# A change to a kernel

A Trainium2 kernel in raw Bass for eight cores. Each change is traced through the code before it is run; then its result is given, and at the end why.

## The inputs

From the reference program:

~~~python
D_MODEL = 1024
BATCH = 8
SEQ = 2048
DEPTH = 1
DEC_BATCH = 128
DEC_SEQ = 4
PAST_LEN = 16384
PAGE_SIZE = 128
D_MIX = D_MODEL
HEAD_DIM = 64
D_ATTN = D_MIX // 2
N_HEADS = D_ATTN // HEAD_DIM
N_KV_HEADS = 2
N_REP = N_HEADS // N_KV_HEADS
D_KV = N_KV_HEADS * HEAD_DIM
D_SSM = D_MIX - D_ATTN
SSM_GROUP = 16
N_SSM_GROUPS = D_SSM // SSM_GROUP
SSM_STATE = 64
WINDOW = 128
BLOCK = WINDOW
NUM_BUCKETS = 32
MAX_DISTANCE = 128
D_FF = 2816
D_IN = D_ATTN + 2 * D_KV + D_SSM
RMS_EPS = 1e-6
NEG_INF = -1e30
DT_MIN = 0.001
DT_MAX = 0.1
kernel_name = 'hymba_swa_sink_s5_macaron_step'
def setup_inputs(seed: int = 0) -> dict:
    key = jax.random.key(seed)
    ks = iter(jax.random.split(key, 40))
    f32 = jnp.float32
    def nrm(shape, scale):
        return jax.random.normal(next(ks), shape, f32) * scale
    w_buf = min(WINDOW, PAST_LEN)
    L, G, P, C = DEPTH, N_SSM_GROUPS, SSM_STATE, SSM_GROUP
    inp = {}
    inp['x_prompt'] = nrm((BATCH, SEQ, D_MODEL), 1.0)
    inp['x_sample'] = nrm((DEC_BATCH, DEC_SEQ, D_MODEL), 1.0)
    inp['cache_k'] = nrm((L, DEC_BATCH, w_buf, N_KV_HEADS, HEAD_DIM), 1.0)
    inp['cache_v'] = nrm((L, DEC_BATCH, w_buf, N_KV_HEADS, HEAD_DIM), 1.0)
    inp['state_ssm_re'] = nrm((L, DEC_BATCH, G, P), 0.3)
    inp['state_ssm_im'] = nrm((L, DEC_BATCH, G, P), 0.3)
    inp['rel_bias'] = nrm((NUM_BUCKETS, N_HEADS), 0.5)
    inp['ffn1_norm'] = 1.0 + nrm((L, D_MODEL), 0.01)
    inp['ffn1_w_gate'] = nrm((L, D_MODEL, D_FF), D_MODEL ** -0.5)
    inp['ffn1_w_up'] = nrm((L, D_MODEL, D_FF), D_MODEL ** -0.5)
    inp['ffn1_w_down'] = nrm((L, D_FF, D_MODEL), D_FF ** -0.5)
    inp['mix_norm'] = 1.0 + nrm((L, D_MODEL), 0.01)
    inp['w_in'] = nrm((L, D_MODEL, D_IN), D_MODEL ** -0.5)
    inp['sinks'] = nrm((L, N_HEADS), 0.5)
    inp['log_dt'] = jax.random.uniform(next(ks), (L, G), f32, math.log(DT_MIN), math.log(DT_MAX))
    inp['a_re'] = -0.5 + nrm((L, G, P), 0.01)
    inp['a_im'] = math.pi * jnp.arange(P, dtype=f32) + nrm((L, G, P), 0.01)
    inp['b_re'] = nrm((L, G, P, C), (2.0 * C) ** -0.5)
    inp['b_im'] = nrm((L, G, P, C), (2.0 * C) ** -0.5)
    inp['c_re'] = nrm((L, G, C, P), (2.0 * P) ** -0.5)
    inp['c_im'] = nrm((L, G, C, P), (2.0 * P) ** -0.5)
    inp['d_skip'] = nrm((L, D_SSM), 0.5)
    inp['w_glu'] = nrm((L, D_SSM, D_SSM), D_SSM ** -0.5)
    inp['b_glu'] = nrm((L, D_SSM), 0.01)
    inp['w_out'] = nrm((L, D_MIX, D_MODEL), D_MIX ** -0.5)
    inp['ffn2_norm'] = 1.0 + nrm((L, D_MODEL), 0.01)
    inp['ffn2_w_gate'] = nrm((L, D_MODEL, D_FF), D_MODEL ** -0.5)
    inp['ffn2_w_up'] = nrm((L, D_MODEL, D_FF), D_MODEL ** -0.5)
    inp['ffn2_w_down'] = nrm((L, D_FF, D_MODEL), D_FF ** -0.5)
    inp['final_norm'] = 1.0 + nrm((D_MODEL,), 0.01)
    return inp
~~~

## The kernel

This version passes the check below. Parts that the changes do not touch are left out, as marked.

~~~python
import contextlib
import numpy as np
import concourse.bass as bass
import concourse.mybir as mybir
from concourse.ap import AP as _AP
from concourse.bass_utils import run_bass_kernel_spmd
F32 = mybir.dt.float32
BF16 = mybir.dt.bfloat16
I32 = mybir.dt.int32
AF = mybir.ActivationFunctionType
ALU = mybir.AluOpType
NCORES = 8
D = 1024
KC = 8
DFF = 2816
NJ = 22
NJH = 11
# ... lines 18 to 22 left out
HALF = [[0, 1], [2, 3, 4]]
HBASE = [0, 1024]
HLEN = [1024, 1088]
HN = 256
NXB = 8
# ... lines 28 to 33 left out
GATE_BANK = (0, 1, 4)
UP_BANK = (2, 3, 5)
# ... lines 36 to 64 left out
    def add(self, name, step):
        sig = Sig(self.es.enter_context(self.nc.semaphore("s_" + name)), step)
        self.every.append(sig)
        return sig
    def dma(self, name):
        if name not in self.dmas:
            self.dmas[name] = self.add("d_" + name, 16)
        return self.dmas[name]
# ... lines 73 to 76 left out
    def matmul(self, *a, **k):
        return self
# ... lines 79 to 85 left out
    def wait_ge(self, sig, key):
        if self.counting:
            return
        v = sig.at[key]
        if self.upto.get(sig, 0) < v:
            self.upto[sig] = v
            self.e.wait_ge(sig.sem, v)
    def after(self, toks):
        for sig, key in toks:
            self.wait_ge(sig, key)
# ... lines 96 to 101 left out
    def pump(self, us, cap=1e9):
# ... lines 103 to 120 left out
class Mem:
# ... lines 122 to 172 left out
    def alloc(self):
# ... lines 174 to 176 left out
        self.hB = sb("hB_s", [128, KC * 1088], BF16)
# ... lines 178 to 204 left out
        self.norms = sb("norms_s", [128, 4, KC], F32)
        self.ones = sb("ones_s", [128, 128], BF16)
# ... lines 207 to 211 left out
        self.ps = [self.es.enter_context(nc.psum_tensor("ps%d" % i, [128, 512], F32))[:] for i in range(6)]
        y = self.es.enter_context(nc.psum_tensor("psy", [128, 1024], F32))
        self.att = y[:, :].rearrange("p (h d r q) -> p h d r q", h=2, d=2, r=4)
        self.ps.append(y[:, 0:512])
        self.ps.append(y[:, 512:1024])
        self.psY = y[:, :].rearrange("p (l n) -> p l n", l=4)
        self.sg = [self.sgt[:, 0:512], self.sgt[:, 512:1024]]
        self.pT = [self.sgt[:, 256 * i:256 * i + 256].bitcast(BF16) for i in range(4)]
        self.rt = [self.rtt[:, 0:512], self.rtt[:, 512:1024]]
# ... lines 221 to 224 left out
        self.ux = [m[:, 1088 * (i + 1):1088 * (i + 1) + 1024].rearrange("p (a n) -> p a n", a=4) for i in range(4)]
        self.kvbuf = self.yS[0][:, 0:1024].bitcast(F32)
        self.q = m[:, 5440:9792].rearrange("p (r t) -> p r t", r=4)
        self.kT = m[:, 9792:11904]
        self.vtok = m[:, 11904:14080].rearrange("p (b n) -> p b n", n=128)
# ... lines 230 to 235 stand in the diff
        self.wkv = k3(at[:, 2048:4096])
        self.wq = [k3(at[:, 4096:5120]), k3(at[:, 5120:6144]), k3(self.wm[:, 0:1024]), k3(self.wm[:, 1024:2048])]
        self.wglu = self.wm[:, :].rearrange("p (k n) -> p k n", k=4)
        v2 = lambda ap: ap.rearrange("p (r n) -> p r n", r=2)
        self.tab, self.Pb, self.Qb, self.Tb, self.Xb, self.gt, self.wo_own = [], [], [], [], [], [], []
        for half in range(2):
            w = self.hf[half]
            wf = w[:, 0:5120].bitcast(F32)
            self.tab.append([v2(wf[:, 0:512]), v2(wf[:, 512:1024])])
            self.Pb.append(v2(wf[:, 1024:1536]))
            self.Qb.append(v2(wf[:, 1536:2048]))
            self.Tb.append(v2(wf[:, 2048:2560]))
            self.Xb.append([v2(w[:, 5120 + 520 * i:5120 + 520 * i + 520]) for i in range(5)] + [v2(self.xbx[:, 520 * i:520 * i + 520]) for i in range(NXB - 5)])
            self.gt.append(w[:, 0:4096].bitcast(F32).rearrange("p (o n) -> p o n", o=4))
            self.wo_own.append([w[:, (7 - c) * HLEN[half]:(7 - c) * HLEN[half] + 1024] for c in range(4)])
        wB = self.hB[:, 5640:7688].bitcast(F32)
# ... lines 252 to 256 left out
        S = self.hB[:, :].bitcast(F32)
# ... lines 258 to 261 left out
        R = self.R = self.mix[:, :].bitcast(F32)
# ... lines 263 to 272 left out
        self.kc = R[:, 5984:6240].bitcast(BF16).rearrange("p (k t n) -> p k t n", k=4, t=4)
# ... lines 274 to 293 left out
    def hs(self, kc, ti):
        hf = 0 if ti < 2 else 1
        t0, n = TT[ti]
        return self.h3[hf][:, kc, t0 - HBASE[hf]:t0 - HBASE[hf] + n]
    def as_(self, jj, ti):
        hf = 0 if ti < 2 else 1
        t0, n = TT[ti]
        return self.a3[:, jj, t0 - HBASE[hf]:t0 - HBASE[hf] + n]
    def xpart(self, ap, ti, k0, nk, o=0, n=None):
        t0, nt = TT[ti]
        n = nt if n is None else n
        return ap[:, KC * t0 + k0 * nt:KC * t0 + (k0 + nk) * nt].rearrange("p (k n) -> p k n", k=nk)[:, :, o:o + n]
    def xs(self, kc, ti, o=0, n=None):
        return self.xpart(self.xT[:, :], ti, kc, 1, o, n)[:, 0, :]
    def weight(self, buf, n):
        if buf[0] == 'ring':
            return self.wf[buf[1]][:, 0:n]
        if buf[0] == 'spare':
            return self.wm[:, 0:n]
        return self.mix[:, 1408 * buf[1]:1408 * buf[1] + n]
# ... lines 314 to 316 left out
            return d["wgu%d" % (item[1] + 1)][item[2]].rearrange("p g k n -> p (g k n)"), 2048
        return d["wd%d" % (item[1] + 1)][item[2], item[3]].rearrange("p j n -> p (j n)"), NJH * 128
NORM_ST = (0, 2, 3, 5)
def xtok(S, st, kc, ti, o=0):
    if st == 0:
# ... lines 322 to 328 stand in the diff
        self.pace = pace
        self.steps = []
        self.bank = [[] for _ in range(8)]
        self.sg = [[], []]
        self.rt = [[], []]
# ... lines 334 to 338 left out
        for f, half in ((0, 0), (0, 1), (1, 0), (1, 1)):
            for h in range(2):
                self.items += [('gu', f, h * NJH + jj) for jj in range(NJH)]
# ... lines 342 to 344 left out
        self.ready = []
# ... lines 346 to 351 left out
        self.h_done = None
# ... lines 353 to 357 left out
    def add(self, *step):
        self.steps.append(step)
    def wload(self, after=()):
        if self.nxt < len(self.items):
            m, i = self.nxt, self.ring_next % 3
            self.nxt += 1
            self.ring_next += 1
            self.add('wload', m, ('ring', i), self.items[m], list(self.ring[i]) + list(after))
            self.ready.append((('ring', i), (self.S.dma('wf%d' % i), m)))
    def wload_spare(self, after):
        m = self.nxt
        self.nxt += 1
        self.add('wload', m, ('spare',), self.items[m], list(after))
        self.ready.append((('spare',), (self.S.dma('spare'), m)))
    def wload_own(self, c):
        self.add('wload', 'own%d' % c, ('mix', c), ('d', 1, 1, c), [self.mixed_end])
        self.w_own[c] = (('mix', c), (self.S.dma('wl%d' % c), 'own%d' % c))
    def wfree(self, buf, tok):
        if buf[0] == 'spare':
            self.wm = [[tok], [tok]]
            return
        self.ring[buf[1]] = [tok]
        self.wload()
    def load_x(self, ti, k0, nk, after=()):
        self.add('x', ti, k0, nk, list(after))
# ... lines 383 to 394 stand in the diff
        rb = (ti + (o > 0)) % 2
        if split:
            self.add('mp', gi, ti, bank, o, n, rb, self.bank[bank], self.rt[rb])
            self.bank[bank] = self.rt[rb] = [(S.ln, (gi, ti, o))]
            yield None
            yield None
        self.add('ms', gi, ti, bank, o, n, rb, self.bank[bank], self.rt[rb], split)
        self.bank[bank] = [(S.ln, (gi, ti, o))]
        yield None
        for kc in range(KC):
            self.add('row', gi, ti, kc, o, n, rb)
            self.rt[rb] = [(S.row, (gi, ti, kc, o))]
            yield 0.15 + 0.6 * n / 512.0
    def norm_first_b(self):
        for ti in HALF[1]:
            for kc in range(KC):
                self.square(0, kc, ti)
                yield 0.7 * TT[ti][1] / 512.0
        for i, ti in enumerate(HALF[1]):
            yield from self.norm_fin(0, ti, 6 + i % 2)
    def final_gen(self, half):
        for i, ti in enumerate(HALF[half]):
            yield None
            yield from self.final_tile(ti, 6 + i % 2, split=True)
    def final_tile(self, ti, bank, o=0, n=None, split=False):
        n = TT[ti][1] if n is None else n
        kc = 0
        for c in self.norm_fin(3, ti, bank, o, n, split):
            if c is not None:
# ... lines 424 to 427 left out
    def ffn(self, f, half, pre=None, last=False):
        S = self.S
        tiles = HALF[half]
        cnt = 0
        for h in range(2):
            order = [[(jj, ti)] for jj in range(NJH) for ti in tiles]
# ... lines 434 to 451 stand in the diff
                n = TT[ti][1]
                if sets is not None and idx < len(sets):
                    bk = sets[idx]
                else:
                    bk = [cnt % 2]
                    cnt += 1
                parts = []
                for (jj, ti), s in zip(grp, bk):
                    key = (f, half, h, jj, ti)
                    parts.append((key, s, wts[jj], self.bank[GATE_BANK[s]], self.bank[UP_BANK[s]], self.sg[s % 2]))
# ... lines 462 to 468 stand in the diff
                    if left[key[3]] == 0:
                        self.wfree(wt[0], self.h_done)
                for _ in grp:
                    yield 'g', h, 16 * n / 2400.0 + 0.04
            if h == 1:
                self.hfree[half] = [self.h_done]
# ... lines 475 to 479 left out
            nb = 4 if h == 1 or pre is not None or last else 2
            st = 1 + h + 3 * f
            for c in range(KC):
                wt = self.ready.pop(0)
                for ti in tiles:
                    self.down(f, half, h, c, ti, wt, cnt % nb)
                    cnt += 1
                    for a in pend:
                        self.square(*a)
                    pend = [(1 if f == 0 else 3, c, ti)] if h == 1 else []
                    yield 'd', h, NJH * TT[ti][1] / 2400.0 + 0.03
                self.a_done = (S.down, (st, c, tiles[-1], 0))
                self.wfree(wt[0], self.a_done)
            for a in pend:
                self.square(*a)
    def down(self, f, half, h, c, ti, wt, b, o=0, n=None):
        n = TT[ti][1] if n is None else n
        st = 1 + h + 3 * f
        key = (st, c, ti, o)
        self.add('down', key, (f, half, h), wt, b, n, self.bank[b])
        self.bank[b] = [(self.S.res, key)]
    def down_last(self):
        chunks = [self.w_own[c] if c < NOWN else self.ready.pop(0) for c in range(KC)]
        cnt = 0
        fin = None
        for k, (ti, o, n) in enumerate(((2, 0, 384), (3, 0, 384), (4, 0, 192), (4, 192, 128))):
            pend = []
            for c in range(KC):
                self.down(1, 1, 1, c, ti, chunks[c], cnt % 4, o, n)
                cnt += 1
                for a in pend:
                    self.square(*a)
                pend = [(3, c, ti, 'act', o, n)]
                if fin is not None:
                    fin.pump(NJH * n / 2400.0)
                yield 'd', 1, NJH * n / 2400.0
            for a in pend:
                self.square(*a)
            if fin is not None:
                fin.drain()
            fin = Stream(self.final_tile(ti, 4 + k % 2, o, n, k < 2), 1.0)
        fin.drain()
    def main(self):
        S = self.S
        self.add('start')
# ... lines 525 to 546 stand in the diff
            if self.slot_no < 4:
                continue
            if not setup.done:
                setup.pump(us)
            if self.tabs_on and not tabs.done:
                tp_slots += 1
                if tp_slots > 4:
                    tabs.pump(us)
            if setup.done and tabs.done:
                nrm.pump(us)
# ... lines 557 to 559 left out
        self.mixed(0, self.ffn(0, 1))
        self.mixed(1, self.ffn(1, 0))
        fin = Stream(self.final_gen(0), 0.2)
        for n, (st, h, us) in enumerate(self.ffn(1, 1, last=True)):
            self.slot_no += 1
            if n >= 4:
                fin.pump(us)
            if 68 <= n < 100 and n % 4 == 0:
                self.add('copy', (n - 68) // 4, [self.h_done])
# ... lines 569 to 571 left out
    def mixed(self, half, main):
# ... lines 573 to 580 left out
        for st, h, us in main:
            self.slot_no += 1
            if (st, h) != stage:
                if stage == ('g', 0):
                    inp.drain()
                    for _ in samp:
                        pass
# ... lines 588 to 599 left out
                stage = (st, h)
                n = 0
            n += 1
            if stage == ('g', 0):
                if n == NJH * len(HALF[1 - half]) - 5:
                    self.no_y = True
                if not inp.done:
                    if n == 10:
                        inp.drain()
                    else:
                        inp.pump(us)
# ... lines 611 to 624 left out
        S = self.S
# ... lines 626 to 639 left out
        S = self.S
# ... lines 641 to 650 left out
    def inproj(self, half):
        S = self.S
        tiles = HALF[half]
# ... lines 654 to 660 left out
        for i, ti in enumerate(tiles[:2]):
# ... lines 662 to 670 left out
        for _ in gs[0]:
# ... lines 672 to 687 left out
        for i, ti in enumerate(tiles):
# ... lines 689 to 706 left out
        for ti in tiles:
# ... lines 708 to 723 left out
    def attention(self, half):
        S = self.S
# ... lines 726 to 736 left out
        first = 8 * half
# ... lines 738 to 750 left out
        self.sg = [list(pt[0]), list(pt[1])]
# ... lines 752 to 769 left out
        S = self.S
# ... lines 771 to 858 left out
        S = self.S
# ... lines 860 to 865 left out
        self.bank[6] = self.bank[7] = [(S.gel, (half, kt))]
        self.rt = [[(S.gel, (half, kt))], [(S.gel, (half, kt))]]
    def ssm_sample(self):
        S = self.S
# ... lines 870 to 874 left out
        self.bank[6] = [(S.supd, 0)]
# ... lines 876 to 881 left out
        self.bank[7] = [(S.sgel, 3)]
        self.rt[0] = [(S.sgel, 3)]
        self.samp_live = False
    def mix_tail(self, half):
        S = self.S
        tiles = HALF[half]
# ... lines 888 to 894 left out
        for ti in tiles:
# ... lines 896 to 906 left out
        def wload(c, i):
            self.add('wo', half, c, ('wm', i), list(self.wm[i]))
            wts[c] = (('wm', i), (S.dma("wom%d" % i), (half, c)))
# ... lines 910 to 934 left out
        for i, ti in enumerate(tiles):
# ... lines 936 to 943 left out
    def sample_attention(self):
        S = self.S
# ... lines 946 to 954 left out
        self.sg = [[(S.ssv, 0)], [(S.ssv, 0)]]
        self.bank[5] = [(S.sden, 0)]
        yield None
        self.add('s_att')
        self.rt[0] = [(S.satt, 0)]
        self.bank[4] = [(S.satt, 0)]
        yield None
class Program:
# ... lines 963 to 966 left out
        self.S = Signals(self.nc, self.es)
# ... lines 968 to 992 left out
    def tensor(self, en):
        S, m, e = self.S, self.m, en.e
        ps = m.ps
        for step in self.plan.steps:
            kind, a = step[0], step[1:]
            if kind == 'mp':
                gi, ti, bank, o, n, rb, had, _ = a
                en.wait_ge(S.const, 'eps')
                en.after(had)
                for kc in range(KC):
                    g = 32 * (kc % 4)
                    en.wait_ge(*sqtok(S, gi, kc, ti, o))
                    mm = e.matmul(ps[bank][g:g + 32, :n], m.ones[:, 0:32], m.hs(kc, ti)[:, o:o + n], start=kc < 4, stop=kc >= 4,
                                  skip_group_check=True)
                mm.then_inc(*S.mp((gi, ti, o)))
            elif kind == 'ms' and a[-1]:
                gi, ti, bank, o, n, rb, _, _, _ = a
                hl = m.rt[rb].bitcast(BF16)
                en.wait_ge(S.mhi, (gi, ti, o))
                en.wait_ge(S.mlo, (gi, ti, o))
                e.matmul(ps[bank][:, :n], m.ones[:], hl[:, 0:n], start=True, stop=False)
                e.matmul(ps[bank][:, :n], m.ones[:], hl[:, 512:512 + n], start=False, stop=True).then_inc(*S.ms((gi, ti, o)))
            elif kind == 'ms':
                gi, ti, bank, o, n, rb, had, _, _ = a
                en.wait_ge(S.const, 'eps')
                en.after(had)
                for kc in range(KC):
# ... lines 1020 to 1027 stand in the diff
                for u, kc in order:
                    for key, s, (buf, t_w), g_had, u_had, _ in parts:
                        f, half, h, jj, ti = key
                        n = TT[ti][1]
                        b = UP_BANK[s] if u else GATE_BANK[s]
# ... lines 1033 to 1041 stand in the diff
                key, (f, half, h), (buf, t_w), b, n, had = a
                st, c, ti, o = key
                en.wait_ge(*t_w)
                en.after(had)
                w3 = m.weight(buf, NJH * 128).rearrange("p (j n) -> p j n", j=NJH)
                for jj in range(NJH):
                    en.wait_ge(S.prod, (f, half, h, jj, ti))
                    mm = e.matmul(ps[b][:, :n], w3[:, jj, :], m.as_(jj, ti)[:, o:o + n], start=jj == 0, stop=jj == NJH - 1)
                mm.then_inc(*S.down(key))
            elif kind == 'proj':
# ... lines 1052 to 1057 left out
                for kc in range(KC):
                    en.wait_ge(S.row, (1, ti, kc, 0))
                    mm = e.matmul(ps[b][:, :n], w[:, kc, :], m.hs(kc, ti), start=kc == 0, stop=kc == KC - 1)
                mm.then_inc(*S.proj(key))
            elif kind == 'vproj':
# ... lines 1063 to 1068 left out
                for kc in range(KC):
                    en.wait_ge(S.row, (1, BLK_TILE[blk], kc, 0))
                    mm = e.matmul(ps[b][0:n, c0:256], m.h3[half][:, kc, l0:l0 + n], m.wkv[:, kc, c0:256], start=kc == 0, stop=kc == KC - 1)
                mm.then_inc(*S.vproj(blk))
            elif kind == 'score':
# ... lines 1074 to 1098 left out
                if s == 0:
# ... lines 1100 to 1102 left out
                    for c, g in corners:
                        mm = scored(c, g, 128 * (n - 1) + 64 if c else 128 * n, c, 256)
                        if c == corners[-1][0]:
                            mm.then_inc(*S.score((n, s, g)))
                else:
                    for c, g in corners:
                        mm = scored(c, g, 128 * n + 64 * c, 1, 0)
                        if c == 1:
                            mm.then_inc(*S.score((n, s, g)))
            elif kind == 'pv':
# ... lines 1113 to 1120 left out
                for h in range(2) if n else (1,):
                    for den in range(2):
                        for g in range(2):
                            gs = slice(64 * g, 64 * g + 64)
                            mm = e.matmul(ps[6 + h][gs, 256 * den:256 * den + 256], m.ones1[:, :] if den else m.vtok[:, n - 1 + h, gs],
                                          m.pT[2 * h + g][:, 0:256], start=den == 0, stop=n == 0, skip_group_check=True)
                for den in range(2):
                    for h in range(2) if n else (0,):
                        hs = slice(64 * h, 64 * h + 64)
                        for g in range(2):
                            gs = slice(64 * g, 64 * g + 64)
                            mm = e.matmul(ps[6 + h][gs, 256 * den:256 * den + 256], m.ones1[hs, :] if den else m.vtok[hs, n - h, gs],
                                          m.pT[g][hs, 256:512], start=n == 0 and den == 0, stop=True, skip_group_check=True)
                mm.then_inc(*S.pv(n))
            elif kind == 'z':
# ... lines 1136 to 1140 left out
                for r in range(2):
                    mm = e.matmul(ps[4 + pr % 2][:, HN * r:HN * r + HN], m.BzU[:, kt, pl, r, :], m.ux[kt][:, pl, :],
                                  start=r == 0, stop=True, skip_group_check=True)
                mm.then_inc(*S.z((half, pr)))
            elif kind == 'y':
# ... lines 1146 to 1150 left out
                for l in range(4):
                    for r in range(2):
                        for pl in range(4):
                            pr = 4 * kt + pl
                            mm = e.matmul(m.psY[32 * pl:32 * pl + 32, l, :], m.CpR[:, pr, l, r, :], m.Xb[half][pr % NXB][:, r, 0:HN],
                                          start=l % 2 == 0 and r == 0, stop=False, skip_group_check=True)
                mm.then_inc(*S.y((half, kt, 'x')))
                for l in range(4):
                    for pl in range(4):
                        mm = e.matmul(m.psY[32 * pl:32 * pl + 32, l, :], m.Kin[:, kt, pl, l, :], m.ux[kt][:, pl, :],
                                      start=False, stop=True, skip_group_check=True)
                mm.then_inc(*S.y((half, kt, 'y')))
            elif kind == 's_z':
# ... lines 1164 to 1167 left out
                for kt in range(4):
                    for pl in range(4):
                        for r in range(2):
                            o = 128 * kt + 32 * pl + 16 * r
                            mm = e.matmul(ps[6][:, o:o + 16], m.BzU[:, kt, pl, r, :], m.uxs[:, kt, pl, :],
                                          start=o == 0, stop=True, skip_group_check=True)
                mm.then_inc(*S.sz(0))
            elif kind == 's_y':
# ... lines 1176 to 1186 left out
                for l in range(4):
                    for pl in range(4):
                        mm = e.matmul(ys[32 * pl:32 * pl + 32, kt, l, :], m.Kin[:, kt, pl, l, :], m.uxs[:, kt, pl, :],
                                      start=False, stop=True, skip_group_check=True)
                if kt == 3:
                    mm.then_inc(*S.sy(0))
            elif kind == 's_sc':
# ... lines 1194 to 1197 left out
                for g in range(2):
# ... lines 1199 to 1201 left out
                    for b in range(16):
                        mm = e.matmul(ps[4 + g][:, 16 * b:16 * b + 16], m.cKT[gs, b, :], m.q[gs, :, 1024 + 4 * b:1028 + 4 * b],
                                      start=False, stop=b == 15)
                    mm.then_inc(*S.ssc(('c', g)))
# ... lines 1206 to 1214 left out
            elif kind == 's_pv':
# ... lines 1216 to 1221 left out
                for g in range(2):
# ... lines 1223 to 1227 left out
                    mm = e.matmul(ps[5][gs, 0:256], m.ones1[:, :], m.pT[g][:, 0:256], start=False, stop=True)
                mm.then_inc(*S.ssv(0))
            elif kind == 'glu':
# ... lines 1231 to 1236 left out
                for oc in range(4):
                    en.after(had[oc])
                    for kt in range(4):
                        mm = e.matmul(ps[4 + oc][:, :n], m.wglu[:, kt, oc * 128:(oc + 1) * 128], m.yS[kt][:, l0:l0 + n], start=kt == 0, stop=kt == 3)
                    mm.then_inc(*S.glu((half, ti, oc)))
            elif kind == 'outp':
                key, half, (buf, t_w), b, had = a
                _, c, ti, _ = key
                l0, n = TT[ti][0] - HBASE[half], TT[ti][1]
                w = m.wo_own[half][buf[1]] if buf[0] == 'own' else m.wm[:, 1024 * buf[1]:1024 * buf[1] + 1024]
                w3 = w.rearrange("p (k n) -> p k n", k=8)
                en.wait_ge(*t_w)
# ... lines 1249 to 1254 left out
                for i in range(8):
# ... lines 1256 to 1258 left out
                    mm = e.matmul(ps[b][:, :n], w3[:, i, :], rhs, start=i == 0, stop=i == 7)
                mm.then_inc(*S.outp(key))
            elif kind == 'setup':
# ... lines 1262 to 1266 left out
                elif label in ('kin_pe0', 'kin_pe1', 'kin_pe2', 'kin_pe3'):
# ... lines 1268 to 1271 left out
                    for tau in range(4):
                        for r in range(2):
                            for pl in range(4):
                                mm = e.matmul(kp[32 * pl:32 * pl + 32, 4 * kt + tau, :], m.BLm[:, 4 * kt + pl, tau, r, :, :].rearrange("p g c -> p (g c)"),
                                              m.C0m[:, 4 * kt + pl, r, :, :].rearrange("p g c -> p (g c)"), start=r == 0, stop=r == 1)
                    mm.then_inc(*S.kin(kt))
    def scalar(self, en):
        S, m, e = self.S, self.m, en.e
        ps = m.ps
        for step in self.plan.steps:
            kind, a = step[0], step[1:]
            if kind == 'start':
                en.wait_ge(S.const, 'eps')
                e.activation(out=m.rtt[:, 0:1], in_=m.epst[:, 0:1], func=AF.Ln).then_inc(*S.warm(0))
            elif kind == 'sq':
                gi, kc, ti, eng, o, n, had = a
                if eng != 'act':
                    continue
                en.wait_ge(*xtok(S, NORM_ST[gi], kc, ti, o))
                en.after(had)
                e.activation(out=m.hs(kc, ti)[:, o:o + n], in_=m.xs(kc, ti, o, n), func=AF.Square).then_inc(*S.sqa((gi, kc, ti, o)))
            elif kind == 'mp':
                gi, ti, bank, o, n, rb, _, rt_had = a
# ... lines 1295 to 1301 stand in the diff
                if not split:
                    en.after(rt_had)
                e.activation(out=rt[:, :n], in_=ps[bank][:, :n], func=AF.Ln, bias=m.epst[:, 0:1], scale=32.0 if split else 1.0).then_inc(*S.ln((gi, ti, o)))
                en.wait_ge(S.ln, (gi, ti, o))
                e.activation(out=rt[:, :n], in_=rt[:, :n], func=AF.Exp, scale=-0.5).then_inc(*S.rstd((gi, ti, o)))
# ... lines 1307 to 1312 stand in the diff
            elif kind == 'proj':
                key, b, _ = a
                half, what, i, ti = key
                n = TT[ti][1]
                l0 = TT[ti][0] - HBASE[half]
# ... lines 1318 to 1339 left out
            elif kind == 'den':
                n, _ = a
                en.wait_ge(S.den, n)
                e.activation(out=m.rt[0], in_=m.rt[0], func=AF.Ln).then_inc(*S.lnd(n))
                en.wait_ge(S.lnd, n)
                e.activation(out=m.rt[0], in_=m.rt[0], func=AF.Exp, scale=-1.0).then_inc(*S.rden(n))
# ... lines 1346 to 1354 left out
            elif kind == 's_y':
                kt, _, rt_had = a
                if kt < 3:
                    continue
# ... lines 1359 to 1365 left out
            elif kind == 's_sc':
                _, sg_had = a
                for g in range(2):
                    en.wait_ge(S.ssc, ('c', g))
                    en.after(sg_had)
                    e.activation(out=m.pT[g][:, 0:256], in_=ps[4 + g][:, 0:256], func=AF.Exp).then_inc(*S.ssx(('c', g)))
            elif kind == 's_sn':
                _, sg_had = a
                for g in range(2):
                    en.wait_ge(S.ssc, ('n', g))
                    en.after(sg_had)
                    e.activation(out=m.pT[2 + g][0:64, 0:256].rearrange("p (b r t) -> p r b t", b=16, r=4),
                                 in_=ps[6 + g][0:64, 0:256].rearrange("p (r b t) -> p r b t", r=4, b=16), func=AF.Exp).then_inc(*S.ssx(('n', g)))
            elif kind == 's_pv':
                rt = m.rt[0]
                en.wait_ge(S.sden, 0)
                e.activation(out=rt[:, 0:256], in_=rt[:, 0:256], func=AF.Ln).then_inc(*S.slnd(0))
                en.wait_ge(S.slnd, 0)
                e.activation(out=rt[:, 0:256], in_=rt[:, 0:256], func=AF.Exp, scale=-1.0).then_inc(*S.srden(0))
            elif kind == 'glu':
                half, ti, _, g_had = a
# ... lines 1387 to 1441 left out
    def vector(self, en):
        S, m, e = self.S, self.m, en.e
        ps = m.ps
        mul, add, sub = ALU.mult, ALU.add, ALU.subtract
        setup = self.setup_dve(en)
        for step in self.plan.steps:
            kind, a = step[0], step[1:]
            if kind == 'start':
                e.memset(m.ones[:], 1.0 / D).then_inc(*S.const('ones'))
                e.memset(m.epst[:], EPS).then_inc(*S.const('eps'))
            elif kind == 'setup_dve':
                next(setup)
            elif kind == 'sq':
                gi, kc, ti, eng, o, n, had = a
                if eng != 'dve':
                    continue
                x = m.xs(kc, ti, o, n)
                en.wait_ge(*xtok(S, NORM_ST[gi], kc, ti, o))
                en.after(had)
                e.tensor_tensor(out=m.hs(kc, ti)[:, o:o + n], in0=x, in1=x, op=mul).then_inc(*S.sqd((gi, kc, ti, o)))
            elif kind == 'mp':
                gi, ti, bank, o, n, rb, _, _ = a
                hl = m.rt[rb].bitcast(BF16)
                en.wait_ge(S.mhi, (gi, ti, o))
                e.tensor_tensor(out=hl[:, 512:512 + n], in0=ps[bank][:, :n], in1=hl[:, 0:n], op=sub).then_inc(*S.mlo((gi, ti, o)))
            elif kind == 'row':
                gi, ti, kc, o, n, rb = a
                x = m.xs(kc, ti, o, n)
                en.wait_ge(S.rstd, (gi, ti, o))
                en.wait_ge(S.dma('norm'), 0)
# ... lines 1472 to 1481 stand in the diff
            elif kind == 'down':
                key, _, _, b, n, _ = a
                st, c, ti, o = key
                x = m.xs(c, ti, o, n)
                en.wait_ge(S.down, key)
                en.wait_ge(*xtok(S, st - 1, c, ti))
                e.scalar_tensor_tensor(out=x, in0=ps[b][:, :n], scalar=0.5, in1=x, op0=mul, op1=add).then_inc(*S.res(key))
            elif kind == 'outp':
# ... lines 1490 to 1492 left out
                x = m.xs(c, ti)
                en.wait_ge(S.outp, key)
                en.wait_ge(*xtok(S, 2, c, ti))
# ... lines 1496 to 1509 left out
            elif kind == 'den':
                n, rt_had = a
                rt = m.rt[0].rearrange("p (h r q) -> p h r q", h=2, r=4)
# ... lines 1513 to 1515 left out
                e.tensor_tensor(out=rt, in0=m.att[:, :, 1], in1=m.ES[:].unsqueeze(1).unsqueeze(3).to_broadcast([128, 2, 4, 64]), op=add).then_inc(*S.den(n))
            elif kind == 'att':
                half, n = a
                q0 = n * 128 - HBASE[half]
                rt = m.rt[0].rearrange("p (h r q) -> p h r q", h=2, r=4)
                en.wait_ge(S.rden, n)
                e.tensor_tensor(out=m.q[:, :, q0:q0 + 128].rearrange("p r (h q) -> p h r q", h=2), in0=m.att[:, :, 0], in1=rt, op=mul).then_inc(*S.attn(n))
# ... lines 1523 to 1647 left out
            elif kind == 's_att':
                v4 = lambda ap: ap.rearrange("p (b r t) -> p b r t", b=16, r=4)
                en.wait_ge(S.srden, 0)
                e.tensor_tensor(out=m.q[:, :, 1024:1088].rearrange("p r (b t) -> p b r t", t=4), in0=v4(ps[4][:, 0:256]),
                                in1=v4(m.rt[0][:, 0:256]), op=mul).then_inc(*S.satt(0))
# ... lines 1653 to 1659 left out
    def setup_dve(self, en):
        S, m, e = self.S, self.m, en.e
        mul, add, sub = ALU.mult, ALU.add, ALU.subtract
        at = [0]
        def done(ins, key=None):
# ... lines 1665 to 1670 left out
        def tt(o, x, y, op, key=None):
# ... lines 1672 to 1679 left out
        def stt(o, x, s, y, op0, op1, key=None):
            chained()
            done(e.scalar_tensor_tensor(out=o, in0=x, scalar=s, in1=y, op0=op0, op1=op1), key)
        def cp(o, x, key=None):
            chained()
            done(e.tensor_copy(out=o, in_=x), key)
        def fill(o, v, key=None):
            chained()
            done(e.memset(o, v), key)
        def cmul(o_r, o_i, a_r, a_i, b_r, b_i, t1, t2, c, first=None):
# ... lines 1690 to 1867 left out
        w1, w2, w3, w4 = [m.R[:, 512 + 256 * i:768 + 256 * i].rearrange("p (a c) -> p a c", a=16) for i in range(4)]
# ... lines 1869 to 1872 left out
        for tau in range(4):
# ... lines 1874 to 1879 left out
            if tau < 3:
                yield from cmul(w3, w4, bc(pm['L1r']), bc(pm['L1i']), cur_r, cur_i, w1, w2, c)
                cp(cur_r, w3)
                yield None, c
                cp(cur_i, w4)
# ... lines 1885 to 1895 left out
    def gpsimd(self, en):
        S, m, e = self.S, self.m, en.e
        d = m.dram
        for step in self.plan.steps:
            kind, a = step[0], step[1:]
            if kind == 'wload':
                key, buf, item, had = a
                src, n = m.wslice(item)
                sig = S.dma({'ring': 'wf%d', 'spare': 'spare%.0s', 'mix': 'wl%d'}[buf[0]] % buf[-1])
                en.after(had)
                e.dma_start(out=m.weight(buf, n), in_=src).then_inc(*sig(key))
# ... lines 1907 to 1933 left out
                e.memset(m.CpR[:], 0.0).then_inc(*S.clear('cpr'))
                e.memset(m.Kin[:], 0.0).then_inc(*S.clear('kin'))
                e.memset(m.C0m, 0.0).then_inc(*S.clear('c0'))
            elif kind == 'setup':
                if a[0] == 'blm_clear':
# ... lines 1939 to 1944 stand in the diff
                en.wait_ge(S.setd, 'phi')
                e.tensor_tensor(out=m.p16, in0=m.j16, in1=m.phi2[:], op=ALU.mult).then_inc(*S.phase('turn'))
            elif kind == 'phase':
                it, = a
                en.wait_ge(S.phase, 'j')
# ... lines 1950 to 1954 left out
    def sync(self, en):
        S, m, e = self.S, self.m, en.e
        d = m.dram
        outs = []
        for step in self.plan.steps:
            kind, a = step[0], step[1:]
            if kind == 'start':
                e.dma_start(out=m.norms[:], in_=d["norms"]).then_inc(*S.dma('norm')(0))
# ... lines 1963 to 2066 left out
            elif kind == 'y_out':
                ti, o, n, k0 = a
                sig = S.dma('y%d%d' % (ti, o))
                en.wait_ge(S.row, (3, ti, k0 + 1, o))
# ... lines 2071 to 2076 left out
def _layout(inputs):
    f32 = np.float32
    xp = np.asarray(inputs["x_prompt"], f32)
    xs = np.asarray(inputs["x_sample"], f32)
    shared = {}
    norms = np.stack([inputs["ffn1_norm"][0], inputs["mix_norm"][0], inputs["ffn2_norm"][0], inputs["final_norm"]], 0)
    shared["norms"] = np.ascontiguousarray(np.asarray(norms, f32).reshape(4, KC, 128).transpose(2, 0, 1))
    for f, pre in ((1, "ffn1"), (2, "ffn2")):
# ... lines 2085 to 2178 left out
~~~

## The check

Each version is built for the chip and then run in the instruction-level simulator with its race detector on. The run must end, and the outputs must be finite and agree with the reference within bounds. A version can fail by a data race, a semaphore race, a deadlock, NaN or inf, wrong values, a read of memory that it has not written, or a refusal by the build. The simulator fills memory that was never written with NaN and refuses most reads of bytes that still belong to an earlier tile.

## Change 1, to the kernel above

~~~diff
--- before.py
+++ after.py
@@ -230,6 +230,7 @@
         self.hf = [self.hA[:, :], self.hB[:, :]]
         self.h3 = [self.hA[:, :].rearrange("p (k t) -> p k t", k=KC), self.hB[:, :].rearrange("p (k t) -> p k t", k=KC)]
         self.a3 = self.aT[:, :].rearrange("p (j t) -> p j t", j=NJH)
+        self.raw = self.hB[:, 0:8192].rearrange("p (i k t) -> p i k t", i=2, k=KC)
         at = self.aT[:, 5 * 1088:5 * 1088 + 6144]
         k3 = lambda ap: ap.rearrange("p (k n) -> p k n", k=KC)
         self.wu = [k3(self.wm[:, 0:1024]), k3(self.wm[:, 1024:2048]), k3(at[:, 0:1024]), k3(at[:, 1024:2048])]
@@ -322,7 +323,7 @@
         return S.dma("x%d%d" % (ti, kc // 2 * 2 if ti == 0 else kc // 4 * 4)), 0
     return S.res, (st, kc, ti, o if st == 5 else 0)
 def sqtok(S, gi, kc, ti, o=0):
-    return (S.sqd if gi == 0 and ti < 2 and kc % 2 else S.sqa), (gi, kc, ti, o)
+    return (S.sqd if gi == 0 and ti < 2 and kc % 4 == 3 else S.sqa), (gi, kc, ti, o)
 class Plan:
     def __init__(self, S, pace):
         self.S = S
@@ -383,12 +384,58 @@
         return self.S.dma("x%d%d" % (ti, k0)), 0
     def square(self, gi, kc, ti, eng='act', o=0, n=None):
         self.add('sq', gi, kc, ti, eng, o, TT[ti][1] if n is None else n, list(self.hfree[0 if ti < 2 else 1]))
-    def squares_now(self, ti):
-        for kc in range(KC):
-            self.square(0, kc, ti, 'dve' if kc % 2 else 'act')
-    def norm_now(self, gi, ti, bank):
-        for _ in self.norm_fin(gi, ti, bank):
-            pass
+    def raw_rows(self, ti, kcs):
+        for kc in kcs:
+            self.add('raw', ti, kc)
+        for kc in kcs:
+            self.square(0, kc, ti, 'dve' if kc % 4 == 3 else 'act')
+    def norm_rows(self, ti, kcs):
+        for kc in kcs:
+            self.add('row', 0, ti, kc, 0, 512, ti)
+            self.rt[ti].append((self.S.row, (0, ti, kc, 0)))
+    def raw_pair(self, grp, sets, sums=None):
+        S = self.S
+        parts = []
+        for (jj, ti), s in zip(grp, sets):
+            key = (0, 0, 0, jj, ti)
+            parts.append((key, s, self.first_w[jj], self.bank[GATE_BANK[s]], self.bank[UP_BANK[s]], self.sg[s % 2]))
+            self.bank[GATE_BANK[s]] = [(S.prod, ('gate', key))]
+            self.bank[UP_BANK[s]] = [(S.prod, key)]
+            self.sg[s % 2] = [(S.prod, key)]
+            self.rt[ti].append((S.prod, ('up', key)))
+        if sums is None:
+            self.add('pair', parts, True, True)
+        elif len(parts) > 1:
+            ti, bank = sums
+            self.add('pair_mm', parts, True, True)
+            self.add('ms', 0, ti, bank, 0, 512, ti, self.bank[bank], (), False)
+            self.bank[bank] = [(S.ln, (0, ti, 0))]
+            self.add('pair', parts, True, False)
+        else:
+            ti, bank = sums
+            self.add('first', parts, ti, bank, self.bank[bank])
+            self.add('ms0', 0, ti, bank, 0, 512, ti, (), (), False)
+            self.bank[bank] = [(S.ln, (0, ti, 0))]
+            self.add('pair', parts, True, False)
+        self.h_done = (S.up, parts[-1][0])
+    def first_pairs(self):
+        S = self.S
+        self.first_w = [self.ready.pop(0) for _ in range(3)]
+        for p in range(4):
+            self.raw_rows(0, (2 * p, 2 * p + 1))
+        self.raw_pair([(0, 0)], (0,), (0, 6))
+        self.norm_rows(0, range(4))
+        self.raw_pair([(1, 0)], (1,))
+        self.norm_rows(0, range(4, 8))
+        self.raw_rows(1, range(4))
+        self.raw_pair([(2, 0)], (2,))
+        self.raw_rows(1, range(4, 8))
+        self.raw_pair([(0, 1), (1, 1)], (0, 1), (1, 7))
+        for jj in range(2):
+            self.wfree(self.first_w[jj][0], (S.up, (0, 0, 0, jj, 1)))
+        self.raw_pair([(2, 1)], (2,))
+        self.wfree(self.first_w[2][0], (S.up, (0, 0, 0, 2, 1)))
+        self.norm_rows(1, range(8))
     def norm_fin(self, gi, ti, bank, o=0, n=None, split=False):
         S = self.S
         n = TT[ti][1] if n is None else n
@@ -434,18 +481,17 @@
             sets = None
             if h == 0:
                 head = [[(0, tiles[0]), (1, tiles[0])]]
+                head += [[(jj, ti)] for ti in tiles[1:] for jj in range(2)]
+                sets = [(0, 1), (2,)]
                 if pre is None:
-                    head += [[(jj, ti)] for ti in tiles[1:] for jj in range(2)]
-                    sets = [(0, 1), (2,)]
+                    order = head + order[sum(len(g) for g in head):]
                 else:
-                    head += [[(2, 0)], [(0, 1), (1, 1)], [(2, 1)]]
-                    sets = [(0, 1), (2,), (0, 1), (2,)]
-                order = head + order[sum(len(g) for g in head):]
+                    pre()
+                    order = order[6:]
+                    sets = None
             left = {jj: len(tiles) for jj in range(NJH)}
             wts = {}
             for idx, grp in enumerate(order):
-                if pre is not None and h == 0 and idx in pre:
-                    pre[idx]()
                 for jj, ti in grp:
                     if jj not in wts:
                         wts[jj] = self.ready.pop(0)
@@ -462,7 +508,7 @@
                     self.bank[GATE_BANK[s]] = [(S.silu, key)]
                     self.bank[UP_BANK[s]] = [(S.prod, key)]
                     self.sg[s % 2] = [(S.prod, key)]
-                self.add('pair', parts)
+                self.add('pair', parts, False, True)
                 for key, s, wt, _, _, _ in parts:
                     self.h_done = (S.up, key)
                     left[key[3]] -= 1
@@ -525,22 +571,19 @@
         tx = [self.load_x(0, 2 * p, 2) for p in range(4)]
         self.wload()
         self.wload([tx[1]])
+        self.wload([tx[3]])
         for p in range(2):
-            self.load_x(1, 4 * p, 4, [tx[3], self.ready[0][1]])
-        self.wload([xtok(S, 0, 0, 1)])
-        self.wload_spare([xtok(S, 0, 4, 1)])
+            self.load_x(1, 4 * p, 4, [tx[3], self.ready[1][1]])
+        self.wload_spare([xtok(S, 0, 0, 1)])
         self.add('hold', [xtok(S, 0, 4, 1)])
         self.add('setup_in')
         sgen = self.setup_gen()
-        self.squares_now(0)
-        self.norm_now(0, 0, 6)
-        self.squares_now(1)
         xrest = [(ti, k0, 4) for ti in (2, 3, 4) for k0 in (0, 4)]
         setup = Stream(sgen, 0.75)
         tabs = Stream(self.tabs_gen(), 0.5)
         nrm = Stream(self.norm_first_b(), 0.8)
         tp_slots = 0
-        for st, h, us in self.ffn(0, 0, pre={1: lambda: self.norm_now(0, 1, 7)}):
+        for st, h, us in self.ffn(0, 0, pre=self.first_pairs):
             self.slot_no += 1
             if self.slot_no >= 40 and self.slot_no % 3 == 0 and xrest:
                 self.load_x(*xrest.pop(0), [self.h_done])
@@ -1020,8 +1063,28 @@
                     en.wait_ge(*sqtok(S, gi, kc, ti, o))
                     mm = e.matmul(ps[bank][:, :n], m.ones[:], m.hs(kc, ti)[:, o:o + n], start=kc == 0, stop=kc == KC - 1)
                 mm.then_inc(*S.ms((gi, ti, o)))
-            elif kind == 'pair':
-                parts, = a
+            elif kind == 'first':
+                parts, ti, bank, had = a
+                (key, s, (buf, t_w), g_had, u_had, _), = parts
+                w4 = m.weight(buf, 2048).rearrange("p (g k n) -> p g k n", g=2, k=KC)
+                en.wait_ge(S.const, 'eps')
+                en.wait_ge(*t_w)
+                en.after(g_had)
+                en.after(u_had)
+                en.after(had)
+                for kc in range(KC):
+                    en.wait_ge(S.row, ('raw', ti, kc))
+                    for u, b in ((0, GATE_BANK[s]), (1, UP_BANK[s])):
+                        mm = e.matmul(ps[b], w4[:, u, kc, :], m.raw[:, ti, kc, :], start=kc == 0, stop=kc == KC - 1)
+                        if kc == KC - 1:
+                            mm.then_inc(*(S.up if u else S.gate)(key))
+                    en.wait_ge(*sqtok(S, 0, kc, ti))
+                    mm = e.matmul(ps[bank], m.ones[:], m.hs(kc, ti), start=kc == 0, stop=kc == KC - 1)
+                mm.then_inc(*S.ms((0, ti, 0)))
+            elif kind in ('pair', 'pair_mm'):
+                parts, raw, here = a
+                if not here:
+                    continue
                 order = [(0, kc) for kc in range(KC)] + [(1, kc) for kc in range(KC)]
                 if len(parts) > 1:
                     order.sort(key=lambda x: x[1])
@@ -1033,9 +1096,12 @@
                         if kc == 0:
                             en.wait_ge(*t_w)
                             en.after(u_had if u else g_had)
-                        en.wait_ge(S.row, (2 if f else 0, ti, kc, 0))
+                        if raw:
+                            en.wait_ge(S.row, ('raw', ti, kc))
+                        else:
+                            en.wait_ge(S.row, (2 if f else 0, ti, kc, 0))
                         w4 = m.weight(buf, 2048).rearrange("p (g k n) -> p g k n", g=2, k=KC)
-                        mm = e.matmul(ps[b][:, :n], w4[:, u, kc, :], m.hs(kc, ti), start=kc == 0, stop=kc == KC - 1)
+                        mm = e.matmul(ps[b][:, :n], w4[:, u, kc, :], m.raw[:, ti, kc, :] if raw else m.hs(kc, ti), start=kc == 0, stop=kc == KC - 1)
                         if kc == KC - 1:
                             mm.then_inc(*(S.up if u else S.gate)(key))
             elif kind == 'down':
@@ -1295,7 +1361,7 @@
                 en.wait_ge(S.mp, (gi, ti, o))
                 en.after(rt_had)
                 e.activation(out=m.rt[rb].bitcast(BF16)[:, 0:n], in_=ps[bank][:, :n], func=AF.Copy).then_inc(*S.mhi((gi, ti, o)))
-            elif kind == 'ms':
+            elif kind in ('ms', 'ms0'):
                 gi, ti, bank, o, n, rb, _, rt_had, split = a
                 rt = m.rt[rb]
                 en.wait_ge(S.ms, (gi, ti, o))
@@ -1307,6 +1373,10 @@
             elif kind == 'pair':
                 for key, s, _, _, _, sg_had in a[0]:
                     n = TT[key[4]][1]
+                    if a[1]:
+                        en.wait_ge(S.prod, ('gate', key))
+                        e.activation(out=m.sg[s % 2], in_=m.sg[s % 2], func=AF.Silu).then_inc(*S.silu(key))
+                        continue
                     en.wait_ge(S.gate, key)
                     en.after(sg_had)
                     e.activation(out=m.sg[s % 2][:, :n], in_=ps[GATE_BANK[s]][:, :n], func=AF.Silu).then_inc(*S.silu(key))
@@ -1472,10 +1542,26 @@
                 en.wait_ge(*xtok(S, NORM_ST[gi], kc, ti, o))
                 e.scalar_tensor_tensor(out=x if gi == 3 else m.hs(kc, ti)[:, o:o + n], in0=x, scalar=m.norms[:, gi, kc:kc + 1],
                                        in1=m.rt[rb][:, :n], op0=mul, op1=mul).then_inc(*S.row((gi, ti, kc, o)))
+            elif kind == 'raw':
+                ti, kc = a
+                en.wait_ge(S.dma('norm'), 0)
+                en.wait_ge(*xtok(S, 0, kc, ti))
+                e.tensor_scalar(out=m.raw[:, ti, kc, :], in0=m.xs(kc, ti), scalar1=m.norms[:, 0, kc:kc + 1], scalar2=None,
+                                op0=mul).then_inc(*S.row(('raw', ti, kc)))
             elif kind == 'pair':
+                for key, s, _, _, _, sg_had in a[0] if a[1] else ():
+                    ti = key[4]
+                    en.wait_ge(S.rstd, (0, ti, 0))
+                    en.wait_ge(S.gate, key)
+                    en.after(sg_had)
+                    e.tensor_tensor(out=m.sg[s % 2], in0=ps[GATE_BANK[s]], in1=m.rt[ti], op=mul).then_inc(*S.prod(('gate', key)))
+                    en.wait_ge(S.up, key)
+                    e.tensor_tensor(out=ps[UP_BANK[s]], in0=ps[UP_BANK[s]], in1=m.rt[ti], op=mul).then_inc(*S.prod(('up', key)))
                 for key, s, _, _, _, _ in a[0]:
                     jj, ti = key[3:]
                     n = TT[ti][1]
+                    if a[1]:
+                        en.wait_ge(S.prod, ('up', key))
                     en.wait_ge(S.silu, key)
                     en.wait_ge(S.up, key)
                     e.tensor_tensor(out=m.as_(jj, ti), in0=ps[UP_BANK[s]][:, :n], in1=m.sg[s % 2][:, :n], op=mul).then_inc(*S.prod(key))
@@ -1939,6 +2025,7 @@
                     en.wait_ge(S.setd, 'bz')
                     e.memset(m.BLm, 0.0).then_inc(*S.clear('blm'))
             elif kind == 'phase_first':
+                en.wait_ge(S.up, (0, 0, 0, 2, 1))
                 e.iota(m.jota, pattern=[[1, HN]], base=0, channel_multiplier=0).then_inc(*S.phase('j'))
                 e.iota(m.j16, pattern=[[0, 16]], base=HN, channel_multiplier=0).then_inc(*S.phase('h'))
                 en.wait_ge(S.phase, 'h')
~~~

### Trace

1. The hunks in diff order:
 - `self.raw`: a bf16 view of `hB[:, 0:8192]`, indices (tile, kc, token).
 - `sqtok`: for tiles 0 and 1 only kc 3 and 7 go to `sqd`.
 - `raw_rows`, `norm_rows`, `raw_pair`, `first_pairs` replace `squares_now` and `norm_now`. They touch banks 0-7, `sg`, `rt`, the ring, and signals such as `row`, `prod`, `up`, `gate` and `ln`.
 - `ffn`: `pre()` emits the first six pairs, then `order[6:]`.
 - `main`: the third ring load moves ahead of the tile 1 loads.
 - PE: new `first`; `pair`/`pair_mm` take flags `raw`, `here`.
 - ScalarE: `ms0`, and an in-place Silu.
 - VectorE: `raw`, plus gate and up scaling.
 - GpSimd: `phase_first` waits for `(S.up, (0,0,0,2,1))`.

2. Shape of `raw`: 2 × 8 × 512 = 8192 columns, and `hB` has 8 × 1088 = 8704. It aliases memory and adds no bytes. `HLEN[0]` is 1024 for tiles 0 and 1, so n is 512 for both, and the unsliced `ps[b]`, `m.sg[...]`, `m.rt[ti]` all match [128, 512].

3. Are the squares issued where they are awaited? `raw_rows` uses `'dve' if kc % 4 == 3 else 'act'`. `sqtok` takes `sqd` under `gi == 0 and ti < 2 and kc % 4 == 3`. These are the same set, {3, 7}. Tiles 2-4 keep `'act'` and `sqa`.

4. Weights. Ring loads 0, 1, 2 go to buffers 0, 1, 2, and item 3 goes to the spare. `ready[1]` exists when tile 1 is loaded because three entries were appended. `first_w` pops items 0-2. `wfree` of buffer 0 reloads at `ring_next % 3 = 0`, then 1, then 2, as items 4, 5, 6. The reload tokens are `up(0,0,0,jj,1)`. In the two-part pair the order sorted by kc ends with gate kc 7 before up kc 7, and the skill states that matmuls complete in program order, so the token covers both reads. Then `order[6:]` starts at jj = 3, whose next `ready` entry is the spare with item 3. The order agrees.

5. First pair on PE. `first` writes gate bank 0, up bank 2 and sum bank 6, three different banks with their own `start` at kc 0. Does interleaving disturb accumulation? The Trainium skill's page on PSUM limits a zero region to its own 2 KiB bank, so the three open groups are independent. Gate and up are incremented on kc 7, `ms` on the last sum. `ms0` is matched only by ScalarE, so PE does not make a second sum; the following `pair` has `here` False and PE skips it.

6. First pair on VectorE. It waits `rstd(0,0,0)`, `gate`, then writes `sg[0] = ps[0] * rt[0]`; waits `up`, then writes `ps[2]` in place. Operand legality: each takes one PSUM input and one SBUF input, and the PSUM output is fp32, a four-byte write. ScalarE waits `('gate', key)` and applies Silu in place. VectorE then waits `('up', key)` and `silu` before multiplying. The same-engine read of `ps[2]` therefore has its wait. The value is silu(rstd · Wg(x·norm)) · rstd · Wu(x·norm); rstd is per token and comes out of the linear product, so the formula holds.

7. Bank reuse. (1,0) uses set 1: banks 1, 3. (2,0) uses set 2: banks 4, 5 and `sg[0]`, which waits `prod` of (0,0). Then (0,1),(1,1) use sets 0, 1 with `g_had = prod('gate', ...)` and `u_had = prod(key)`. The gate token follows VectorE's only read of the gate bank, and ScalarE reads `sg` instead. The up token follows the final multiply. (2,1) waits for (2,0) in the same way. Later ordinary pairs read those tokens from `self.bank` and `self.sg`.

8. Can the order cycle? VectorE: raw tile 0, pair (0,0), rows 0-3, pair (1,0), rows 4-7, raw tile 1 kc 0-3, pair (2,0), raw kc 4-7, pair (0,1)+(1,1), pair (2,1), rows of tile 1. PE: `first`, (1,0), (2,0), `pair_mm`, tile 1 sum into bank 7, (2,1). ScalarE: squares 0, Ln/Exp, Silu (0,0), Silu (1,0), squares 1 kc 0-2, Silu (2,0), squares 4-6, Ln/Exp 1, Silu (0,1), (1,1), (2,1). VectorE's tile 1 products wait `rstd(0,1,0)`; that waits the bank 7 sum, which waits squares that precede it on ScalarE and kc 7 on VectorE before that pair. PE reaches that sum after `pair_mm`, whose needs are raw rows and earlier products. `pair` is added after `ms`, so ScalarE makes rstd before it waits for the gate products. No cycle remains.

9. Counters. `row` is raised only by VectorE, in its program order, with distinct keys `('raw', ti, kc)` and `(0, ti, kc, 0)`. `prod` runs gate, up, gate, up, prod, prod for the double pair, again only VectorE. `up` and `gate` remain PE only. No other engine joins these signals in the printed code.

10. `rt` lifetime. `rt[0]` and `rt[1]` are fresh for tiles 0 and 1, so `rt_had = ()` skips no earlier user other than ScalarE's own `warm` write to column 0 of `rtt`; Ln overwrites that column, but only behind its wait for `ms`, which PE raises after waiting for ScalarE's squares, issued after `warm`. The lists gain every row and `('up', key)`; the up read comes after the gate read, so a later `norm_fin` that takes `self.rt[rb]` waits for all readers. The first later row rebinds the list, so a captured list does not grow a future token.

11. `hs` lifetime. Rows overwrite squares in `hA`. Each row waits `rstd`, which waits `ms`, after PE has read all eight squares. Raw matmuls read `hB`, not `hA`, so rows of tile 0 may run beside pair (1,0).

12. Does setup write `hB` while raw is still read? This is the riskiest place: `S`, `wB` and `hf[1]` all alias it. `setup.pump` starts at `slot_no` 4, and `pre()` yields no slot, so the streamed setup steps follow all six pairs in the plan. VectorE's setup is behind its multiply for (2,1), which waited `up(0,0,0,2,1)`, PE's last raw matmul. GpSimd has its own wait for that event at the item 6 load, which stands ahead of `phase_first`; the added wait in `phase_first` repeats it, and `Lane.wait_ge` drops the repeat. `blm_clear` waits `setd`, thus VectorE. The targets of `setup_in` and the address of `C0m` with its clearing step are left out, so no printed line shows an early write there.

13. Does the GpSimd wait hang? Loads 4-6 stand earlier on that queue and wait for earlier or the same PE events; the first pairs need only items 0-2, loaded before. PE reaches `up(2,1)` without anything behind `phase_first`.

14. Remaining pairs: jj = 3 to 10 wait `row(0, ti, kc, 0)`, provided for both tiles by `norm_rows`. `down` waits ordinary `prod` keys, raised also in the raw path. Slots in this phase are 16 + 16 + 22 + 16 = 70, and the six late x loads fall at 42 to 57, so all are issued.

15. Weighing: orders, banks and values close. The riskiest new access is `raw` in `hB` against setup scratch, closed by VectorE's `en.wait_ge(S.up, key)` and by GpSimd's wait for `(S.up, (0, 0, 0, 2, 1))`, first made at the item 6 load. The unprinted early setup writes leave a possible race as the main doubt. The forecast is a pass.

Verdict before the run: it passes the check (chance of passing: 80 in 100).

### Result

The version passed the check. It also gave the right result on a Trainium2 chip.

## Why change 1 passed

A near version deadlocked:

~~~text
DeadlockException: Deadlock detected!
simulate(): machine quiescent with 5 timeline(s) still parked — deadlock:
  Core 0: DVE waits for ACT, ACT waits for DVE.
  Core 0: DVE is stuck at I-11593 (EventSemaphore, just before kernel.py:1553): s_rstd (Sem108) is 1 and must be >= 2. ACT I-10000 (Activation, kernel.py:1368) would add 1, but comes 7 instructions after I-9993, where ACT is stuck; 19 more instructions would add to it.
[cut]
~~~

From that version to this one:

~~~diff
--- before.py
+++ after.py
@@ -406,4 +406,10 @@
         if sums is None:
             self.add('pair', parts, True, True)
+        elif len(parts) > 1:
+            ti, bank = sums
+            self.add('pair_mm', parts, True, True)
+            self.add('ms', 0, ti, bank, 0, 512, ti, self.bank[bank], (), False)
+            self.bank[bank] = [(S.ln, (0, ti, 0))]
+            self.add('pair', parts, True, False)
         else:
             ti, bank = sums
@@ -425,9 +431,7 @@
         self.raw_pair([(2, 0)], (2,))
         self.raw_rows(1, range(4, 8))
-        self.raw_pair([(0, 1), (1, 1)], (0, 1))
+        self.raw_pair([(0, 1), (1, 1)], (0, 1), (1, 7))
         for jj in range(2):
             self.wfree(self.first_w[jj][0], (S.up, (0, 0, 0, jj, 1)))
-        self.add('ms', 0, 1, 7, 0, 512, 1, self.bank[7], (), False)
-        self.bank[7] = [(S.ln, (0, 1, 0))]
         self.raw_pair([(2, 1)], (2,))
         self.wfree(self.first_w[2][0], (S.up, (0, 0, 0, 2, 1)))
@@ -1078,5 +1082,5 @@
                     mm = e.matmul(ps[bank], m.ones[:], m.hs(kc, ti), start=kc == 0, stop=kc == KC - 1)
                 mm.then_inc(*S.ms((0, ti, 0)))
-            elif kind == 'pair':
+            elif kind in ('pair', 'pair_mm'):
                 parts, raw, here = a
                 if not here:
~~~

The easiest place to break is the double pair (0,1),(1,1), which mixes two engines' orders. VectorE first waits `en.wait_ge(S.rstd, (0, ti, 0))` with ti = 1, then writes the product that raises `('gate', key)`. ScalarE waits `en.wait_ge(S.prod, ('gate', key))` before its in-place Silu, and it also makes that rstd in its `ms` step.

The near version put `'pair'` with `here` True before the `'ms'` step for tile 1. ScalarE then met the Silu first and waited for VectorE, while VectorE waited for the Exp behind that Silu. The message agrees: s_rstd is 1 (tile 0 only) and must be 2, and I-10000 comes 7 instructions after I-9993. Counting two waits with Silus, then wait, Ln, wait, Exp gives that distance, so I-9993 is the wait before the Silu of (0,1). The shown text does not name its semaphore, but it says that ACT waits for DVE, and the code there waits for the gate product that VectorE raises.

In this version `self.add('pair_mm', parts, True, True)` lets PE alone run the matmuls, `'ms'` follows, and `self.add('pair', parts, True, False)` comes last. ScalarE and VectorE match only `'pair'`, and `if not here: continue` stops PE repeating it. So Ln and Exp stand before the Silu. The deciding rule comes from the code: each engine walks one plan in order, and no wait may need a later step of the engine it blocks. The version passed in the simulator and, separately, on a chip.

The trace in hindsight. The forecast was right. Step 8 decided it: it lists ScalarE's "Ln/Exp 1, Silu (0,1), (1,1), (2,1)" and names the reason, that `pair` is added after `ms`. That is the order the near version lacked. The recounts hold: 70 slots, x loads at 42 to 57, 8192 of 8704 columns. Steps 12 and 13 rested partly on left-out lines: the `setup_in` targets, the `C0m` clearing step and the place of `phase_first` in the plan. The pass settles step 12's doubt about a race for the simulated run, since the detector was on and reported none.

To carry over. When a plan step is read by several engines and a normalisation is moved after the matmuls, list each engine's own order of steps and check that whatever makes a value stands before any step of the same engine that waits for a product of it.
